# Staging buffers for the down-projection operand loads, and the point at which two further buffers shared with the pair-sum lanes join the rotation

A Trainium2 kernel in Tile, reviewed for correctness before it was run.

## The reference

~~~python
import math
import jax, jax.numpy as jnp
from jax import lax
import numpy as np
D_MODEL = 1024
BATCH = 1
SEQ = 1024
DEPTH = 1
HEAD_DIM = 64
BLOCK = 128
A_Q_HEADS = 16
A_KV_HEADS = 2
A_GROUP = A_Q_HEADS // A_KV_HEADS
A_WINDOW = 128
B_PATTERNS = ((128, 1), (512, 4), (2048, 16))
B_HEADS_PER_GROUP = 8
B_HEADS = B_HEADS_PER_GROUP * len(B_PATTERNS)
A_Q_W = A_Q_HEADS * HEAD_DIM
A_KV_W = A_KV_HEADS * HEAD_DIM
B_W = B_HEADS * HEAD_DIM
B_OUT_W = B_HEADS_PER_GROUP * HEAD_DIM
IN_W = A_Q_W + 2 * A_KV_W + 3 * B_W + 2 * D_MODEL
D_FF = -(-8 * D_MODEL // (3 * 256)) * 256
ROPE_THETA = 10000.0
LN_EPS = 1e-5
DEEPNORM_ALPHA = (2 * DEPTH) ** 0.25
DEEPNORM_BETA = (8 * DEPTH) ** -0.25
NEG_INF = -1e30
kernel_name = "hybrid_swa_sink_dilated_gated_deepnorm_adaln"
def layer_norm(x, g, b):
    xf = x.astype(jnp.float32)
    mu = jnp.mean(xf, axis=-1, keepdims=True)
    xc = xf - mu
    var = jnp.mean(xc * xc, axis=-1, keepdims=True)
    y = xc * lax.rsqrt(var + LN_EPS)
    return (y * g.astype(jnp.float32) + b.astype(jnp.float32)).astype(x.dtype)
def rope(x, positions):
    half = HEAD_DIM // 2
    inv = ROPE_THETA ** (-jnp.arange(half, dtype=jnp.float32) / half)
    ang = positions.astype(jnp.float32)[..., None] * inv
    cos = jnp.cos(ang)[:, :, None, :]
    sin = jnp.sin(ang)[:, :, None, :]
    xf = x.astype(jnp.float32)
    x1, x2 = xf[..., :half], xf[..., half:]
    out = jnp.concatenate([x1 * cos - x2 * sin, x2 * cos + x1 * sin], axis=-1)
    return out.astype(x.dtype)
def banded_window_attention(q, k, v, n_back, sink=None):
    N, T, Hkv, G, dh = q.shape
    nblk = -(-T // BLOCK)
    pad = nblk * BLOCK - T
    qp = jnp.pad(q, ((0, 0), (0, pad), (0, 0), (0, 0), (0, 0)))
    kp = jnp.pad(k, ((0, 0), (BLOCK, pad), (0, 0), (0, 0)))
    vp = jnp.pad(v, ((0, 0), (BLOCK, pad), (0, 0), (0, 0)))
    qb = qp.reshape(N, nblk, BLOCK, Hkv, G, dh)
    kb = kp.reshape(N, nblk + 1, BLOCK, Hkv, dh)
    vb = vp.reshape(N, nblk + 1, BLOCK, Hkv, dh)
    kw = jnp.concatenate([kb[:, :-1], kb[:, 1:]], axis=2)
    vw = jnp.concatenate([vb[:, :-1], vb[:, 1:]], axis=2)
    s = jnp.einsum('nbqhgd,nbkhd->nbhgqk', qb, kw,
                   preferred_element_type=jnp.float32) * (dh ** -0.5)
    qi = jnp.arange(BLOCK)[:, None]
    ki = jnp.arange(2 * BLOCK)[None, :]
    dist = qi + BLOCK - ki
    kpos = jnp.arange(nblk)[:, None, None] * BLOCK + ki[None] - BLOCK
    mask = (dist >= 0) & (dist <= n_back) & (kpos >= 0)
    s = jnp.where(mask[None, :, None, None], s, NEG_INF)
    m = jnp.max(s, axis=-1)
    if sink is not None:
        sk = sink.astype(jnp.float32).reshape(Hkv, G)[None, None, :, :, None]
        m = jnp.maximum(m, sk)
    p = jnp.exp(s - m[..., None])
    denom = jnp.sum(p, axis=-1)
    if sink is not None:
        denom = denom + jnp.exp(sk - m)
    o = jnp.einsum('nbhgqk,nbkhd->nbqhgd', p, vw.astype(jnp.float32))
    denom_t = jnp.moveaxis(denom, -1, 2)
    o = o / denom_t[..., None]
    lse = jnp.moveaxis(m, -1, 2) + jnp.log(denom_t)
    o = o.reshape(N, nblk * BLOCK, Hkv, G, dh)[:, :T]
    lse = lse.reshape(N, nblk * BLOCK, Hkv, G)[:, :T]
    return o.astype(q.dtype), lse
def dilated_attention(q, k, v, window, dilation):
    Bn, T, H, dh = q.shape
    r = dilation
    tsub = -(-T // r)
    pad = tsub * r - T
    def to_strided(t):
        t = jnp.pad(t, ((0, 0), (0, pad), (0, 0), (0, 0)))
        return t.reshape(Bn, tsub, r, H, dh).transpose(0, 2, 1, 3, 4).reshape(Bn * r, tsub, H, dh)
    o, lse = banded_window_attention(to_strided(q)[:, :, :, None], to_strided(k), to_strided(v),
                                     window // r)
    o = o[:, :, :, 0].reshape(Bn, r, tsub, H, dh).transpose(0, 2, 1, 3, 4).reshape(Bn, tsub * r, H, dh)[:, :T]
    lse = lse[:, :, :, 0].reshape(Bn, r, tsub, H).transpose(0, 2, 1, 3).reshape(Bn, tsub * r, H)[:, :T]
    return o, lse
def mixer(u, positions, w_in, sinks, w_branch_a, w_branch_b, w_o):
    Bn, T, _ = u.shape
    proj = jnp.einsum('btd,de->bte', u, w_in)
    sizes = [A_Q_W, A_KV_W, A_KV_W, B_W, B_W, B_W, D_MODEL]
    offs, acc = [], 0
    for s_ in sizes:
        acc += s_
        offs.append(acc)
    qa, ka, va, qb, kb, vb, ga, gb = jnp.split(proj, offs, axis=-1)
    qa = rope(qa.reshape(Bn, T, A_Q_HEADS, HEAD_DIM), positions).reshape(Bn, T, A_KV_HEADS, A_GROUP, HEAD_DIM)
    ka = rope(ka.reshape(Bn, T, A_KV_HEADS, HEAD_DIM), positions)
    va = va.reshape(Bn, T, A_KV_HEADS, HEAD_DIM)
    oa, _ = banded_window_attention(qa, ka, va, A_WINDOW - 1, sinks)
    ya = jnp.einsum('bte,ed->btd', oa.reshape(Bn, T, A_Q_W), w_branch_a)
    qb = rope(qb.reshape(Bn, T, B_HEADS, HEAD_DIM), positions)
    kb = rope(kb.reshape(Bn, T, B_HEADS, HEAD_DIM), positions)
    vb = vb.reshape(Bn, T, B_HEADS, HEAD_DIM)
    outs, lses = [], []
    for g, (window, dil) in enumerate(B_PATTERNS):
        sl = slice(g * B_HEADS_PER_GROUP, (g + 1) * B_HEADS_PER_GROUP)
        o_g, l_g = dilated_attention(qb[:, :, sl], kb[:, :, sl], vb[:, :, sl], window, dil)
        outs.append(o_g)
        lses.append(l_g)
    o_all = jnp.stack(outs).astype(jnp.float32)
    wts = jax.nn.softmax(jnp.stack(lses), axis=0)
    ob = jnp.sum(wts[..., None] * o_all, axis=0).astype(u.dtype)
    yb = jnp.einsum('bte,ed->btd', ob.reshape(Bn, T, B_OUT_W), w_branch_b)
    merged = jax.nn.sigmoid(ga) * ya + jax.nn.sigmoid(gb) * yb
    return jnp.einsum('btd,de->bte', merged, w_o)
def swiglu(u, w_gate_up, w_down):
    h = jnp.einsum('btd,df->btf', u, w_gate_up)
    hg, hu = jnp.split(h, 2, axis=-1)
    return jnp.einsum('btf,fd->btd', jax.nn.silu(hg) * hu, w_down)
def setup_inputs(seed: int = 0) -> dict:
    key = jax.random.key(seed)
    ks = jax.random.split(key, 20)
    f32 = jnp.float32
    nrm = lambda k, shape, scale: jax.random.normal(k, shape, f32) * scale
    x = jax.random.normal(ks[0], (BATCH, SEQ, D_MODEL), f32)
    c = jax.random.normal(ks[1], (BATCH, D_MODEL), f32)
    offset = jax.random.randint(ks[2], (BATCH, 1), 0, 1024, dtype=jnp.int32)
    positions = offset + jnp.arange(SEQ, dtype=jnp.int32)[None, :]
    return {
        "x": x,
        "c": c,
        "positions": positions,
        "w_ada": nrm(ks[3], (DEPTH, D_MODEL, 6 * D_MODEL), 0.1 * D_MODEL ** -0.5),
        "b_ada": nrm(ks[4], (DEPTH, 6 * D_MODEL), 0.01),
        "w_in": nrm(ks[5], (DEPTH, D_MODEL, IN_W), D_MODEL ** -0.5),
        "sinks": nrm(ks[6], (DEPTH, A_Q_HEADS), 1.0),
        "w_branch_a": nrm(ks[7], (DEPTH, A_Q_W, D_MODEL), A_Q_W ** -0.5),
        "w_branch_b": nrm(ks[8], (DEPTH, B_OUT_W, D_MODEL), B_OUT_W ** -0.5),
        "w_o": nrm(ks[9], (DEPTH, D_MODEL, D_MODEL), DEEPNORM_BETA * D_MODEL ** -0.5),
        "ln1_g": 1.0 + nrm(ks[10], (DEPTH, D_MODEL), 0.02),
        "ln1_b": nrm(ks[11], (DEPTH, D_MODEL), 0.02),
        "w_gate_up": nrm(ks[12], (DEPTH, D_MODEL, 2 * D_FF), D_MODEL ** -0.5),
        "w_down": nrm(ks[13], (DEPTH, D_FF, D_MODEL), DEEPNORM_BETA * D_FF ** -0.5),
        "ln2_g": 1.0 + nrm(ks[14], (DEPTH, D_MODEL), 0.02),
        "ln2_b": nrm(ks[15], (DEPTH, D_MODEL), 0.02),
    }
def reference(x, c, positions, w_ada, b_ada, w_in, sinks, w_branch_a, w_branch_b, w_o,
              ln1_g, ln1_b, w_gate_up, w_down, ln2_g, ln2_b):
    c_act = jax.nn.silu(c)
    for l in range(DEPTH):
        mod = (jnp.einsum('bd,de->be', c_act, w_ada[l]) + b_ada[l])[:, None, :]
        shift_m, scale_m, gate_m, shift_f, scale_f, gate_f = jnp.split(mod, 6, axis=-1)
        u = x * (1.0 + scale_m) + shift_m
        y = mixer(u, positions, w_in[l], sinks[l], w_branch_a[l], w_branch_b[l], w_o[l])
        x = layer_norm(DEEPNORM_ALPHA * x + (1.0 + gate_m) * y, ln1_g[l], ln1_b[l])
        u = x * (1.0 + scale_f) + shift_f
        y = swiglu(u, w_gate_up[l], w_down[l])
        x = layer_norm(DEEPNORM_ALPHA * x + (1.0 + gate_f) * y, ln2_g[l], ln2_b[l])
    return x
_drawn_inputs = setup_inputs
def setup_inputs(seed=0):
    import zlib
    import numpy as np
    out = dict(_drawn_inputs(seed))
    spreads = {}
    factors = {'b_ada': 7.675,
     'sinks': 8.0,
     'ln1_g': 2.804,
     'ln1_b': 2.72,
     'ln2_g': 2.873,
     'ln2_b': 2.865}
    for name, (base, spread) in spreads.items():
        noise = np.random.default_rng([zlib.crc32(name.encode()), seed]).standard_normal(out[name].shape)
        drawn = base * np.exp(spread * noise) if base else spread * noise
        out[name] = __import__('jax').numpy.asarray(drawn.astype(out[name].dtype))
    for name, factor in factors.items():
        out[name] = (out[name] * factor).astype(out[name].dtype)
    return out
~~~

## The kernel before

This version deadlocked:

~~~text
DeadlockException: Deadlock detected!
Tile dn_14263 (needed by I-14264, InstDMACopy from kernel.py::1383) is waiting for a slot of tag 'a_raw' of pool 'ev' (bufs=1); all of that tag's slots are held by a_raw_14254.
If the tiles on a line above must be live at the same time, raise bufs= for their tag or give some of them another tag.
  line 1591, in kernel: with tile.TileContext(nc) as tc:
~~~

Parts that the change does not touch are left out, as marked.

~~~python
import math
from contextlib import ExitStack
import numpy as np
import concourse.bass as bass
import concourse.tile as tile
from concourse import mybir
from concourse._compat import with_exitstack
F32 = mybir.dt.float32
F32R = mybir.dt.float32r
I32 = mybir.dt.int32
AF = mybir.ActivationFunctionType
OP = mybir.AluOpType
PSUM = bass.MemoryType.PSUM
DRAM = bass.MemoryType.DRAM
P = 128
T = 1024
D = 1024
KC = D // P
HD = 64
NB = T // P
TH = T // 2
A_PAIRS = 8
B_PAIRS = 4
B_DIL = (1, 4, 16)
D_FF = 2816
NF = D_FF // P
ALPHA = 2.0 ** 0.25
EPS = 1e-5
NEG = -1e30
QS = HD ** -0.5
TWO_PI = (6.28125, 0.0019350051879882812, 3.0199159819567866e-07)
PI_F = 3.1415925
ROUND = 12582912.0
SWAP16 = [(i + 16) % 32 for i in range(32)]
class Weights:
# ... lines 36 to 41 left out
    def send(self):
        while self.sent < min(len(self.jobs) if self.limit is None else self.limit, len(self.done) + self.ahead):
            raw = self.pool.tile([P, 512], F32, name="w_raw", tag="w_raw", bufs=self.ahead)
# ... lines 45 to 52 left out
    def step(self):
# ... lines 54 to 60 left out
        if dest is None:
            hi, lo = [self.pool.tile([P, 512], F32R, name=s, tag=s, bufs=4) for s in ("w_hi", "w_lo")]
# ... lines 63 to 79 left out
PRODUCTS = ("b11", "b21", "t2", "t1", "t3", "b22", "t4")
class Pairs:
# ... lines 82 to 84 left out
    def load(self, p):
        self.raws[p] = [self.pool.tile([P, T], F32, name=f"r{s + 1}", bufs=2) for s in range(2)]
        for s in range(2):
            self.nc.sync.dma_start(self.raws[p][s], self.source(p, s))
    def first_load(self, p):
        self.first[p] = []
        for h in (H0, H1):
            raw = self.wpool.tile([P, TH], F32, name="w_raw", tag="w_raw", bufs=3)
            self.nc.sync.dma_start(raw, self.source(p, 0)[:, h])
            self.first[p].append(raw)
    def add(self, p, step, own=None):
        r1, r2 = self.raws[p]
        tt = self.nc.gpsimd.tensor_tensor
        if step == 0:
            self.sums[p] = own or [self.pool.tile([P, TH], F32, name=n, bufs=1) for n in ("s1", "s2")]
# ... lines 100 to 112 left out
    def split(self, p, i):
        hi, lo = [self.wpool.tile([P, 512], F32R, name=s, tag=s, bufs=4) for s in ("w_hi", "w_lo")]
# ... lines 115 to 119 left out
def decoder_layer(ctx: ExitStack, tc: tile.TileContext, I, out, dbg=None):
    nc = tc.nc
    dbg = dbg or {}
    const = ctx.enter_context(tc.tile_pool(name="const", bufs=1))
    wpool = ctx.enter_context(tc.tile_pool(name="wpool", bufs=2))
    bigu = ctx.enter_context(tc.tile_pool(name="bigu", bufs=8))
    dram = ctx.enter_context(tc.tile_pool(name="dram", bufs=1, space=DRAM))
    ctx.enter_context(tc.manual_schedule())
    c_raw = const.tile([P, KC], F32, name="c_raw")
    nc.sync.dma_start(c_raw, I["c"])
    b_pp = const.tile([P, 48], F32, name="b_pp")
    ident = const.tile([P, P], F32, name="ident")
    nc.scalar.dma_start(ident, I["k_ident"])
    ones_r = const.tile([P, P], F32R, name="ones")
# ... lines 134 to 137 left out
    c_act = const.tile([P, KC], F32, name="c_act")
# ... lines 139 to 142 left out
    def wide(name, pool, parts=((0, 0), (0, 1), (1, 0), (1, 1))):
        ts = {(s, t, k): pool.tile([P, 4, TH], F32R, name=f"{name}{s}{t}{k}", tag="big")
# ... lines 145 to 147 left out
    mods_all = const.tile([P, KC, 2], F32, name="mods")
# ... lines 149 to 155 left out
    EARLY = 3
# ... lines 157 to 168 left out
    EARLY_PAIRS = 4
# ... lines 170 to 175 left out
    def pair_dest(store, key, pool, name):
        def dest():
            if key not in store:
                store[key] = [pools[pool(key)].tile([P, 2, D], F32R, name=name, tag="big"), 0]
# ... lines 180 to 189 left out
    tab = ph1.enter_context(tc.tile_pool(name="tab", bufs=1, side="right"))
    ps_pj = ph1.enter_context(tc.tile_pool(name="ps_pj", bufs=2, space=PSUM))
    ps_s = ph1.enter_context(tc.tile_pool(name="ps_s", bufs=2, space=PSUM))
    ps_t = ph1.enter_context(tc.tile_pool(name="ps_t", bufs=2, space=PSUM))
    ps_o = ph1.enter_context(tc.tile_pool(name="ps_o", bufs=2, space=PSUM))
    cos_t = tab.tile([P, T], F32, name="cos_t")
    sin_t = tab.tile([P, T], F32, name="sin_t")
    mask = tab.tile([P, 3, P], F32, name="mask")
    mask_c = tab.tile([P, P], F32, name="mask_c")
    sinks = tab.tile([P, 16], F32, name="sinks")
    nsinks = tab.tile([P, 16], F32, name="nsinks")
    freq = tab.tile([P, 3], F32, name="freq")
    oa_d = dram.tile([A_PAIRS, P, T], F32, name="oa_d")
    ob_d = dram.tile([B_PAIRS, P, T], F32, name="ob_d")
    ga_d = dram.tile([2 * KC, P, T], F32, name="ga_d")
    t_d = dram.tile([4, 4, P, TH], F32, name="t_d")
    st_d = dram.tile([B_PAIRS, 3, 2, 2, T], F32, name="st_d")
    wt_d = dram.tile([B_PAIRS, 3, 2, T], F32, name="wt_d")
    wa_d = dram.tile([A_PAIRS, 2, T], F32, name="wa_d")
    h_d = dram.tile([NF, P, T], F32, name="h_d")
    hs_d = dram.tile([NF // 2, 4, P, TH], F32, name="hs_d")
    wt2_d = dram.tile([NF // 2, 4, P, TH], F32, name="wt2_d")
    early = {}
    early_src = [*range(EARLY), 46 + early_gate_dc]
    NE = len(early_src)
    with tc.tile_pool(name="pro", bufs=2) as pro:
        one = pro.tile([P, P], F32, name="one", bufs=1)
# ... lines 217 to 219 left out
        def fetch(j):
            wa_t[j] = pro.tile([P, 2, D], F32, name="wa", bufs=4)
            xt_t[j] = pro.tile([P, T], F32, name="xt", bufs=4)
# ... lines 223 to 228 left out
        HEAD = slice(0, 2 * P), slice(2 * P, T)
        def fetch_early(e, *parts):
            if e not in raw_t:
                raw_t[e] = pro.tile([P, T], F32, name="e_raw", bufs=NE)
# ... lines 233 to 248 left out
        diag = pro.tile([P, KC, P], F32, name="diag", bufs=1)
# ... lines 250 to 253 left out
        c_all = pro.tile([P, D], F32, name="c_all", bufs=1)
        pc = [ps_t.tile([P, TH], F32, name="pt") for _ in range(2)]
        def keep_warm(n):
            junk = ps_o.tile([P, TH], F32, name="po")
# ... lines 258 to 264 left out
        def ada_sum(j, ss=(0, 1)):
            if j == 0:
                nc.vector.tensor_scalar(b_pp[:, 8:16], b_pp[:, 8:16], 1.0, None, op0=OP.add)
                raw = pro.tile([P, 2], F32, name="mod_raw", bufs=1)
# ... lines 269 to 276 left out
        def modulate(j, ts=(0, 1)):
            mod = mod_t[j]
            if j not in low_t:
                low_t[j] = pro.tile([P, T], F32, name="ut", bufs=2)
# ... lines 281 to 343 left out
        def early_high(j, part=None):
            if j not in early_w:
                pair = [pro.tile([P, T], F32R, name=s, bufs=NE) for s in ("e_hi", "e_lo")]
# ... lines 347 to 349 left out
                early[j] = [pool.tile([P, TH], F32, name=("pj", "s", "po", "pt")[j]) for _ in range(2)]
# ... lines 351 to 410 left out
    att = ph1.enter_context(tc.tile_pool(name="att", bufs=2, side="right", reuse_waits="tile"))
# ... lines 412 to 435 left out
    def project(e, evacuate):
# ... lines 437 to 442 left out
        ps = [ps_pj.tile([P, TH], F32, name="pj") for _ in range(2)]
# ... lines 444 to 452 left out
    def rotary(e, r, then):
        res = att.tile([P, T], F32, name="o", bufs=4) if e == 2 else att.tile([P, T], F32, name="r", bufs=1)
        def evacuate(t, ps):
            a = att.tile([P, TH], F32, name="ra", bufs=2)
            b = att.tile([P, TH], F32, name="rb", bufs=2)
# ... lines 458 to 466 left out
    LO, HI = slice(0, 64), slice(64, 128)
    def q_stacks(e, r, box):
        def stack(res, h):
            own, other = ((LO, HI), (HI, LO))[h]
            q = att.tile([P, T], F32R, name="qs", bufs=4)
# ... lines 472 to 478 left out
    def k_stacks(e, r, box):
        def stack(res, h):
            own, other = ((LO, HI), (HI, LO))[h]
            kh = att.tile([P, T], F32R, name="kh", bufs=4)
            kl = att.tile([P, T], F32R, name="kl", bufs=4)
# ... lines 484 to 493 left out
    def values(e, r, box):
        vt = att.tile([P, T], F32, name="vt", bufs=1)
        box["v"] = v = att.tile([P, NB, P], F32, name="v", bufs=2)
        def turn(h):
            pt = ps_t.tile([P, 4, P], F32, name="pt")
# ... lines 499 to 507 left out
    def scores(un, qr):
        box, prev, st = un["box"], un["prev"], un["st"]
        probs = att.tile([P, 2, 2, 2, P], F32, name="probs", bufs=2)
        un["probs", qr] = probs
        khs, kls = (box["kh"], box["kl"]) if "kv" not in un else ([kv_a["kh"][un["kv"]]] * 2, [kv_a["kl"][un["kv"]]] * 2)
        pss = [ps_s.tile([P, 2, 2, P], F32, name="s") for _ in range(2)]
# ... lines 514 to 540 left out
    def turn_probs(un, qr):
        probs, half = un.pop(("probs", qr)), qr // 2
        if qr % 2 == 0:
            un["pts", half] = att.tile([P, 2, 8, P], F32, name="ptsb", bufs=2)
# ... lines 545 to 547 left out
        for h in range(2):
            if not (h and together):
                pt = ps_t.tile([P, 4, P], F32, name="pt")
# ... lines 551 to 557 left out
    def weigh(un, half):
# ... lines 559 to 565 left out
        po = ps_o.tile([P, TH], F32, name="po")
        pts = un.pop(("pts", half))
        if half == 0:
            un["o"] = att.tile([P, T], F32, name="o", bufs=4)
# ... lines 570 to 580 left out
    def send_stats(un):
        p, g = un["b"]
        pt = ps_t.tile([P, 4, P], F32, name="pt")
        nc.tensor.transpose(pt[:32, 0, :], un["st"].rearrange("p a h b -> p (a h b)"), ident)
        sr = att.tile([32, P], F32, name="sr", bufs=2)
# ... lines 586 to 588 left out
    def keep_sums(un):
        p, st = un["a"], un["st"]
        es = att.tile([P, 2, NB], F32, name="es", bufs=2)
# ... lines 592 to 596 left out
    def send_sums(p):
        es = sums.pop(("es", p))
        pt = ps_t.tile([P, 4, P], F32, name="pt")
        nc.tensor.transpose(pt[:16, 0, :], es.rearrange("p h b -> p (h b)"), ident)
        sr = att.tile([32, P], F32, name="sr", bufs=2)
        nc.vector.tensor_copy(sr[:16], pt[:16, 0, :])
        (nc.gpsimd if p == A_PAIRS - 1 else nc.sync).dma_start(wa_d[p].rearrange("h (b q) -> (h b) q", q=P), sr[:16])
    def fetch_bcast(key, src):
        last = key in [(B_PAIRS - 1, g) for g in range(3)]
        wb = att.tile([P, T], F32, name="vt" if last else "wb", bufs=1)
# ... lines 607 to 615 left out
    def combine_load(p):
        buf = att.tile([P, T], F32, name="cst", bufs=1)
# ... lines 618 to 672 left out
    def stream():
        for n, un in enumerate(units):
# ... lines 675 to 685 left out
            if n == 0:
                g = att.tile([P, T], F32, name="wb", bufs=1)
                yield from project(46 + lead_gate_dc, lambda t, ps: act_sigmoid(g[:, t * TH:(t + 1) * TH], ps))
                nc.sync.dma_start(ga_d[lead_gate_dc], g)
        for dc in tail_gates:
            last = dc == tail_gates[-1]
            g = att.tile([P, T], F32, name="vt" if last else "r", bufs=1)
# ... lines 693 to 733 left out
    def input_sums(k, c, i):
        cols = slice(c * 256, (c + 1) * 256)
        if i == 0:
            sums["x", c] = buf = att.tile([P, T], F32, name=("cst", "wb")[c], bufs=1)
# ... lines 738 to 754 left out
    LEAD = 6
# ... lines 756 to 758 left out
    g_early = att.tile([P, T], F32, name="cst", bufs=1)
# ... lines 760 to 764 left out
    for s in range(len(subs) + 2):
# ... lines 766 to 769 left out
        if s < len(subs):
            un, qr = subs[s]
            if qr == 0:
                un["st"] = att.tile([P, 2, 2, NB], F32, name="st", bufs=3)
# ... lines 774 to 800 left out
    misc = ctx.enter_context(tc.tile_pool(name="misc", bufs=1, side="right", reuse_waits="tile"))
    gp_ctx = ExitStack()
    gp = gp_ctx.enter_context(tc.tile_pool(name="gp", bufs=1, side="right", reuse_waits="tile"))
    pools["low"] = low = ctx.enter_context(tc.tile_pool(name="low", bufs=6, reuse_waits="tile"))
    ph2b = ExitStack()
    mix = ph2b.enter_context(tc.tile_pool(name="mix", bufs=2, reuse_waits="tile"))
    ps2x = ExitStack()
    ps_2 = ps2x.enter_context(tc.tile_pool(name="ps_2", bufs=8, space=PSUM, reuse_waits="tile"))
    o_src = [oa_d[p] for p in range(A_PAIRS)] + [ob_d[p] for p in range(B_PAIRS)]
    o_raws, o_sent, o_made = [], [0], [0]
    def send_parts(upto):
        while o_sent[0] < min(upto, len(o_src)) and len(o_raws) < 2:
            raw = mix.tile([P, T], F32, name="o_raw", bufs=2)
# ... lines 814 to 817 left out
    def o_part(pool):
# ... lines 819 to 822 left out
        hl = pool.tile([P, 2, T], F32R, name="o_hl", tag="big")
# ... lines 824 to 827 left out
    def fetch_last():
        wb = mix.tile([P, T], F32, name="gt", bufs=2)
# ... lines 830 to 832 left out
    shsc = misc.tile([P, 2, KC], F32, name="shsc")
    def ada_steps():
        for m in (2, 3, 4):
            acc = mix.tile([P, T], F32, name="acc", bufs=1)
            raws = {}
            for k in range(KC + 1):
                if k < KC:
                    raws[k] = mix.tile([P, T], F32, name="a_raw", bufs=2)
# ... lines 841 to 847 left out
            if m == 2:
                gt = mix.tile([P, T], F32, name="gate2", bufs=1)
                nc.sync.dma_start(gt, I["b_ada"][:, m * D:(m + 1) * D].to_broadcast([P, D]))
                hl = [mix.tile([P, T], F32R, name="a_hl", tag="a_raw", bufs=2) for _ in range(2)]
# ... lines 852 to 854 left out
                for t in range(2):
                    s = slice(t * TH, (t + 1) * TH)
                    ps = ps_2.tile([P, TH], F32, name="p2")
# ... lines 858 to 862 left out
            else:
                ps = ps_2.tile([P, TH], F32, name="p2")
# ... lines 865 to 871 left out
    B = {}
    def operand(name, pool):
        B[name] = [pool.tile([P, 4, TH], F32R, name=f"{name}{s}", tag="big") for s in ("h", "l")]
# ... lines 875 to 894 left out
    T_AT = {"t1": 0, "t3": 1, "t4": 2, "t2": 3}
    t_todo = [(name, k) for name in ("t2", "t1", "t3", "t4") for k in (0, 2)]
    t_raw = []
    def load_sums(pool, tag, n):
        for _ in range(n):
            name, k = t_todo.pop(0)
            raw = pool.tile([P, 2, TH], F32, name="xs", tag=tag, bufs=2)
# ... lines 902 to 925 left out
    def early_gate(p):
        gated[p] = mix.tile([P, TH], F32, name="gy", tag="half", bufs=4)
# ... lines 928 to 942 left out
    for n in range(2 * EARLY_PAIRS):
        p, i = divmod(n, 2)
        acc.setdefault(p, []).append(ps_2.tile([P, TH], F32, name="p2"))
# ... lines 946 to 963 left out
    def gate_pair(p, i, x, ps, g):
        first, second = gate_pairs[p]
        if i == 0:
            g["c11"] = mix.tile([P, TH], F32, name="gy", tag="half", bufs=4)
# ... lines 968 to 971 left out
        elif i == 2:
            g["gt"] = mix.tile([P, T], F32, name="gt", bufs=2)
            nc.scalar.activation(g["gt"][:, H0], x, AF.Copy)
        elif i == 3:
            g["sx"] = gp.tile([P, T], F32, name="sx", bufs=1)
# ... lines 977 to 989 left out
    for p in range(len(gate_pairs)):
        ps = dict(zip("ab", acc[p])) if p in acc else {}
        g, last = {}, p == len(gate_pairs) - 1
        for i in range(7):
# ... lines 994 to 997 left out
            if bank not in ps:
                ps[bank] = ps_2.tile([P, TH], F32, name="p2")
# ... lines 1000 to 1023 left out
    zp = ctx.enter_context(tc.tile_pool(name="zp", bufs=2, side="right", reuse_waits="tile"))
    merged = [zp.tile([P, 4, T], F32, name="zt", tag="zt") for _ in range(2)]
    def mrg(dc, t):
        return merged[dc // 4][:, dc % 4, t * TH:(t + 1) * TH]
    def fetch_gate(i):
        if KC <= i < len(steps):
            gts[i] = mix.tile([P, T], F32, name="gt", bufs=2)
            nc.sync.dma_start(gts[i], ga_d[i - KC])
    def merge(b, dc, t, ps, g):
# ... lines 1033 to 1038 left out
        else:
            tmp = mix.tile([P, TH], F32, name="gy", tag="half", bufs=4)
# ... lines 1041 to 1049 left out
    for i, (b, dc) in enumerate(steps):
# ... lines 1051 to 1053 left out
        ps = [ps_2.tile([P, TH], F32, name="p2") for _ in range(2)]
# ... lines 1055 to 1083 left out
    def norm_params(n):
        gb = misc.tile([P, 2, D], F32, name="gb", tag="gb")
# ... lines 1086 to 1089 left out
    def half_stats(tb, eh):
        if tb not in bst:
            bst[tb] = misc.tile([P, 2, 6], F32, name="bst", bufs=3)
        nc.vector.bn_stats(bst[tb][:, eh], zrow(tb)[:, eh * 512:(eh + 1) * 512])
    def moments(tb):
        mv = misc.tile([P, 2], F32, name="bmv", bufs=3)
        nc.vector.bn_aggr(mv, bst.pop(tb))
        rs = misc.tile([P, 2], F32, name="brs", bufs=3)
# ... lines 1098 to 1120 left out
    zt = [zp.tile([P, 4, T], F32, name="zt", tag="zt") for _ in range(2)]
# ... lines 1122 to 1127 left out
    def fetch_x(tb, eh, pool):
        xr_t[tb, eh] = pool.tile([P, 512], F32, name="xr", tag="half" if eh == 0 else "r", bufs=XB[eh])
        nc.sync.dma_start(xr_t[tb, eh], I["x"][tb * P:(tb + 1) * P, eh * 512:(eh + 1) * 512])
    def fetch_pair(tb, tag):
        pair = mix.tile([P, T], F32, name="xr2", tag=tag, bufs=2)
# ... lines 1133 to 1138 left out
    banks = [ps_2.tile([P, TH], F32, name="p2") for _ in range(NB)]
# ... lines 1140 to 1156 left out
    gx = ctx.enter_context(tc.tile_pool(name="gx", bufs=2, side="right", reuse_waits="tile"))
    x2_ctx = ExitStack()
    x2p = x2_ctx.enter_context(tc.tile_pool(name="x2p", bufs=1, side="right", reuse_waits="tile"))
    ps_f = ctx.enter_context(tc.tile_pool(name="ps_f", bufs=6, space=PSUM, reuse_waits="tile"))
    ps_x = ctx.enter_context(tc.tile_pool(name="ps_x", bufs=2, space=PSUM, reuse_waits="tile"))
    lnpp = misc.tile([P, 2, KC], F32, name="lnpp")
# ... lines 1163 to 1171 left out
    def gain(tb, eh, gb1):
        c = slice(eh * 512, (eh + 1) * 512)
        z = zrow(tb)[:, c]
        nc.vector.tensor_tensor(z, z, gb1[:, 0, c], op=OP.mult)
        nc.vector.tensor_tensor(z, z, gb1[:, 1, c], op=OP.add)
    def turned(dst, t, dc):
        px = ps_x.tile([P, 4, P], F32, name="px")
        for i in range(4):
            nc.tensor.transpose(px[:, i, :], zt[t][:, i, dc * P:(dc + 1) * P], ident)
        nc.scalar.activation(dst, px.rearrange("p a b -> p (a b)"), AF.Identity,
                             bias=lnpp[:, 1, dc:dc + 1], scale=lnpp[:, 0, dc:dc + 1])
    raw11 = low.tile([P, 4, TH], F32, name="raw11", tag="big")
    raw21 = x2p.tile([P, 4, TH], F32, name="raw21")
    def early_input(dc):
        name, raw, k = ("b11", raw11, dc) if dc < 4 else ("b21", raw21, dc - 4)
        if name not in B:
            operand(name, bigu)
        turned(raw[:, k], 0, dc)
        split_to(name, k, raw[:, k], nc.gpsimd)
    gu = Pairs(nc, gx, wpool, lambda p, s: I["w_gate_up"][s * NF + p])
    INPUT_AT = {4: (7,), 5: (3, 5, 7), 6: (3, 5, 7), 7: (3,)}
    spare = misc.tile([P, 4, TH], F32, name="spare", tag="gb")
    input_dc = iter(range(KC))
    fetch_x(0, 1, x2p)
    fetch_x(1, 1, x2p)
    for tb in range(NB):
        half_stats(tb, 0)
        ps = ps_f.tile([P, TH], F32, name="pf")
        for k in range(KC):
            mac(ps, m_blk(k, tb), w_late[k // 2](k % 2), k == 0, k == KC - 1)
            if k in INPUT_AT.get(tb, ()):
                early_input(next(input_dc))
        residual(ps, tb, 1)
        if tb + 2 < NB:
            fetch_x(tb + 2, 1, x2p)
        half_stats(tb, 1)
        normalize(tb)
        if tb in (1, 2):
            gu.load(tb - 1)
            for step in range(3):
                gu.add(tb - 1, step, [spare[:, 1], gx.tile([P, TH], F32, name="s3", bufs=1)] if tb == 2 and step == 0 else None)
        if tb in (3, 4):
            gu.split(tb - 3, 0)
            gu.split(tb - 3, 1)
            gu.add(tb - 3, 3)
        if tb == 5:
            gu.first_load(2)
    acc = {}
    for name, pool in (("t2", bigu), ("t1", bigu), ("t3", low), ("b22", low)):
        operand(name, pool)
    raw_t2 = low.tile([P, 4, TH], F32, name="raw_t2", tag="big")
    late, gated = {}, {}
    def late_input(k):
        r12, r22 = [spare[:, 2 + i] if k == 3 else x2p.tile([P, TH], F32, name="r", tag="r", bufs=6) for i in range(2)]
        turned(r12, 1, k)
        turned(r22, 1, k + 4)
        late[k] = r12, r22
        nc.vector.tensor_tensor(raw11[:, k], r12, raw11[:, k], op=OP.subtract)
        nc.vector.tensor_tensor(raw_t2[:, k], r22, raw11[:, k], op=OP.subtract)
        nc.vector.tensor_tensor(r12, r22, r12, op=OP.subtract)
    def late_rest(name, ks=range(4)):
        if name not in B:
            operand(name, low)
        for k in ks:
            r12, r22 = late[k]
            split_to(name, k, {"t2": raw_t2[:, k], "t1": raw11[:, k], "t3": r12, "b22": r22, "t4": raw21[:, k]}[name])
    def early_gate(p):
        gated[p] = spare[:, 0] if p == 1 else wpool.tile([P, TH], F32, name="w_raw", tag="w_raw", bufs=3)
        nc.scalar.activation(gated[p], acc[p][0], AF.Copy)
        nc.vector.tensor_tensor(gated[p], gated[p], acc[p].pop(1), op=OP.add)
    opening = [(p, i) for p in range(EARLY_PAIRS) for i in range(2)] + [(0, 2), (0, 3), (0, 4)]
    for n, (p, i) in enumerate(opening[:-3]):
        acc.setdefault(p, []).append(ps_f.tile([P, TH], F32, name="pf"))
        product(gu, acc[p][i], i, True, (lambda: late_input(n - 1)) if 1 <= n <= 4 else None)
        if 1 <= n <= 4:
            late_rest("t1", (n - 1,))
            late_rest("t2", (n - 1,))
        if n:
            gu.split(*opening[n + 3])
        if n in (2, 4, 6):
            early_gate(n // 2 - 1)
        if n == 2:
            gu.first_load(3)
        if n == 5:
            late_rest("t3")
        if n == 6:
            late_rest("b22")
        if n == 7:
            for k in range(4):
                nc.vector.tensor_tensor(raw21[:, k], raw21[:, k], raw_t2[:, k], op=OP.subtract)
    jobs = [(p, i) for p in range(NF) for i in range(2 if p < EARLY_PAIRS else 0, 7)]
    prepared = [3]
    def g_prepare(upto):
        while prepared[0] < min(upto, len(jobs)):
            p, i = jobs[prepared[0]]
            if i == 5 and p > 1:
                gu.add(p, 3)
            gu.split(p, i)
            prepared[0] += 1
    def last_ada():
        acc5 = misc.tile([P, T], F32, name="gate5", bufs=1)
        for k in range(KC):
            raw = ev.tile([P, T], F32, name="a_raw", bufs=1)
            nc.scalar.dma_start(raw, I["w_ada"][k * P:(k + 1) * P, 5 * D:])
            yield
            yield
            yield
            if k == 0:
                nc.vector.tensor_scalar(acc5, raw, c_act[:, 0:1], None, op0=OP.mult)
            else:
                nc.vector.scalar_tensor_tensor(acc5, raw, c_act[:, k:k + 1], acc5, op0=OP.mult, op1=OP.add)
            yield
        hl = [ev.tile([P, T], F32R, name=n, tag=n, bufs=1) for n in ("a_raw", "a_lo")]
        split(*hl, acc5)
        yield
        nc.sync.dma_start(acc5, I["b_ada"][:, 5 * D:].to_broadcast([P, D]))
        yield
        for t in range(2):
            s = slice(t * TH, (t + 1) * TH)
            ps = ps_x.tile([P, TH], F32, name="px")
            for x in range(2):
                nc.tensor.matmul(ps, ones_r, hl[x][:, s], start=x == 0, stop=x == 1)
            nc.vector.tensor_tensor(acc5[:, s], ps, acc5[:, s], op=OP.add)
        nc.vector.tensor_scalar(acc5, acc5, 1.0, None, op0=OP.add)
        gates[5] = acc5
    ada = last_ada()
    NP = NF // 2
    ORDER = (0, 1, 2, 3, 5, 4, 6)
    sets = [(kind, j) for kind in "wh" for j in range(NP)]
    def sum_set(kind, j, x, y):
        queue = nc.gpsimd if (kind, j) == ("h", NP - 1) else nc.scalar
        for i, halves in enumerate((x, y)):
            f = 2 * j + i
            src = I["w_down"][f * P:(f + 1) * P, :] if kind == "w" else h_d[f]
            for t in range(2):
                queue.dma_start(halves[t], src[:, t * TH:(t + 1) * TH])
        for _ in range(5):
            yield
        (x0, x1), (y0, y1) = x, y
        tt = nc.vector.tensor_tensor
        while not granted():
            yield
        if kind == "w":
            tt(x0, x1, x0, op=OP.subtract)
            tt(x1, y1, x1, op=OP.subtract)
            yield
            while not granted():
                yield
            tt(y1, y1, x0, op=OP.subtract)
            tt(y0, y0, y1, op=OP.subtract)
        else:
            tt(y1, x1, y1, op=OP.add)
            tt(x1, x0, x1, op=OP.subtract)
            yield
            while not granted():
                yield
            tt(x0, y1, x0, op=OP.subtract)
            tt(y0, y0, x0, op=OP.subtract)
        yield
        yield
        for i, tile in enumerate((x0, x1, y0, y1)):
            nc.sync.dma_start((wt2_d if kind == "w" else hs_d)[j, i], tile)
        for _ in range(5):
            yield
    lanes, slot = [None] * 3, [False]
    def granted():
        free, slot[0] = slot[0], False
        return free
    def lane_tiles(lane):
        if lane == 0:
            tiles = [wpool.tile([P, TH], F32, name="w_raw", tag="w_raw", bufs=3) for _ in range(3)]
            tiles.append(gx.tile([P, TH], F32, name="s3", bufs=1))
            return tiles[:2], tiles[2:]
        if lane == 1:
            tiles = [ev.tile([P, T], F32, name=n, tag=n, bufs=1) for n in ("a_raw", "a_lo")]
        else:
            gb = misc.tile([P, 2, D], F32, name="gb", tag="gb")
            tiles = [gb[:, 0], gb[:, 1]]
        return [[x[:, H0], x[:, H1]] for x in tiles]
    def sums_ahead(p, i):
        slot[0] = p == NF or i in (0, 5, 6)
        for lane, first in enumerate(((4, 0), (8, 0), (4, 3))):
            if lanes[lane] and next(lanes[lane], "end") == "end":
                lanes[lane] = None
            if (not lanes[lane] and (p, i) > first and p < (20, NF + 1, 19)[lane] and sets
                    and (sets[0][0] == "w" or 2 * sets[0][1] + 1 < p - (p < NF and i < 3))):
                lanes[lane] = sum_set(*sets.pop(0), *lane_tiles(lane))
                next(lanes[lane])
    dn_raw, dn_op, loaded = {}, {}, [0]
    DN = 7 * NP
    raw_places = ["r2", "r1"] * 2
    def raw_place(u):
        if u == 12:
            raw_places[:0] = ["w_hi", "w_lo"] * 2
        if u == 28:
            raw_places[:0] = ["a_raw", "a_lo"]
        place = raw_places.pop(0)
        raw_places.append(place)
        if place[0] == "w":
            return [wpool.tile([P, 512], F32, name="dnw", tag=place, bufs=4) for _ in range(2)]
        pool, bufs = (gx, 2) if place[0] == "r" else (ev, 1)
        raw = pool.tile([P, 2, TH], F32, name="dn", tag=place, bufs=bufs)
        return [raw[:, 0], raw[:, 1], raw]
    def dn_load(upto):
        while loaded[0] < min(upto, DN):
            u = loaded[0]
            loaded[0] += 1
            i, j = ORDER[u // NP], u % NP
            raw = dn_raw[u] = raw_place(u)
            f = 2 * j + (i in (1, 5, 6))
            rows = slice(f * P, (f + 1) * P)
            nc.sync.dma_start(raw[0], {0: h_d[f][:, H0], 1: h_d[f][:, H0], 2: hs_d[j, 0], 3: hs_d[j, 3], 4: hs_d[j, 1],
                                          5: hs_d[j, 2], 6: h_d[f][:, H1]}[i])
            nc.sync.dma_start(raw[1], {0: I["w_down"][rows, H0], 1: I["w_down"][rows, H0], 2: wt2_d[j, 3], 3: wt2_d[j, 0],
                                          4: wt2_d[j, 1], 5: I["w_down"][rows, H1], 6: wt2_d[j, 2]}[i])
    def dn_prepare(upto, ahead):
        while len(dn_op) < min(upto, DN):
            u = len(dn_op)
            dn_load(u + 1)
            op = dn_op[u] = pools["bigu" if u % 14 < 8 else "low"].tile([P, 2, 2, TH], F32R, name="dn", tag="big")
            raw = dn_raw.pop(u)
            if len(raw) == 3:
                split(op[:, 0], op[:, 1], raw[2])
            else:
                for i in range(2):
                    split(op[:, 0, i], op[:, 1, i], raw[i])
            dn_load(u + 1 + ahead)
    n = 0
    for p in range(NF):
        ps = dict(zip("ab", acc.pop(p))) if p in acc else {}
        if p == 1:
            x2_ctx.close()
            ev = ctx.enter_context(tc.tile_pool(name="ev", bufs=1, side="right", reuse_waits="tile"))
        s, g = {}, [None, None]
        def kept(name):
            if p:
                return ev.tile([P, TH], F32, name=name, bufs=4 if name == "g" else 1)
            return x2p.tile([P, TH], F32, name="r", tag="r", bufs=6)
        for i in range(7):
            if (p, i) in jobs:
                g_prepare(n + 3)
            if (p, i) == (0, 5):
                early_gate(3)
            bank = "abacaca"[i]
            if bank not in ps and (p, i) in jobs:
                ps[bank] = ps_f.tile([P, TH], F32, name="pf")
            if (p, i) in jobs:
                product(gu, ps[bank], i, i in (0, 1, 3))
                n += 1
            x = ps.get(bank)
            if i in (0, 2):
                g[i // 2] = gated.get(p) if i == 0 else None
                if not g[i // 2]:
                    g[i // 2] = kept("g")
                    nc.scalar.activation(g[i // 2], x, AF.Copy)
            if (p, i) == (0, 2):
                g_prepare(4)
                late_rest("t4")
            if i in (3, 4):
                s[i] = kept(f"c{i}")
                nc.scalar.activation(s[i], x, AF.Copy)
            if i in (1, 5):
                t = i // 5
                if t or p not in gated:
                    nc.vector.tensor_tensor(g[t], g[t], x, op=OP.add)
                if t or p:
                    nc.scalar.activation(g[t], g[t], AF.Silu)
            if i == 4:
                nc.gpsimd.tensor_tensor(s[4], s[4], s[3], op=OP.add)
            if i == 6:
                nc.vector.tensor_tensor(g[0], g[0], x, op=OP.mult)
                nc.vector.tensor_tensor(g[1], g[1], s[4], op=OP.mult)
                for t in range(2):
                    nc.sync.dma_start(h_d[p][:, t * TH:(t + 1) * TH], g[t])
            if (p, i) == (0, 4):
                nc.scalar.activation(g[0], g[0], AF.Silu)
            if p + 1 < NF:
                if i == 5 and p + 2 < NF:
                    gu.load(p + 2)
                if i in (2, 3, 4) and p:
                    gu.add(p + 1, i - 2)
            else:
                if i == 0:
                    dn_load(2)
                if i >= 3:
                    dn_prepare(2 * i - 4, 4)
            sums_ahead(p, i)
            if p > 1:
                next(ada, None)
    gb1 = norm_params(1)
    GAINS = {(n, (2 if n == 3 else 3) + t * (1 if n == 3 else 2)): (t + n // 2 * 4, (n + 1) // 2 % 2) for n in range(4) for t in range(4)}
    def dn_add(tb, eh, ps, first):
        es = slice(eh * 512, (eh + 1) * 512)
        z = zrow(tb)[:, es]
        tmp = ev.tile([P, TH], F32, name="g", bufs=4)
        nc.vector.tensor_tensor(tmp, ps, gates[5][:, es], op=OP.mult)
        nc.vector.scalar_tensor_tensor(z, z, ALPHA if first else 1.0, tmp, op0=OP.mult, op1=OP.add)
    def dn_mac(ps, u, t, first, last):
        op, c = dn_op[u], slice(t * P, (t + 1) * P)
        for n, (x, y) in enumerate(((0, 0), (0, 1), (1, 0))):
            nc.tensor.matmul(ps, op[:, x, 0, c], op[:, y, 1], start=first and n == 0, stop=last and n == 2,
                             skip_group_check=True)
    st8 = gx.tile([P, TH], F32, name="s3", bufs=1)
    for tb in range(NB):
        bst[tb] = st8[:, tb * 12:(tb + 1) * 12].rearrange("p (a b) -> p a b", a=2)
    bank_a = [ps_f.tile([P, TH], F32, name="pf") for _ in range(4)]
    bank, norms = None, []
    def norm_steps():
        norms[:] = [x for x in norms if next(x, "end") != "end"]
    for n, i in enumerate(ORDER[:-1]):
        if i in (1, 3):
            bank = [(ps_f, ps_x)[t // 2].tile([P, TH], F32, name=("pf", "px")[t // 2]) for t in range(4)]
        ps = bank if i % 2 else bank_a
        tb0, eh, first = {0: (0, 0, True), 1: (0, 0, False), 2: (0, 1, True), 3: (4, 1, True), 4: (4, 1, False),
                          5: (0, 1, False)}[i]
        shared = NP - 3 if i in (3, 4) else NP
        for j in range(shared):
            u = n * NP + j
            dn_prepare(u + 13, 9)
            for t in range(4):
                dn_mac(ps[t], u, t, i in (0, 1, 3) and j == 0, j == NP - 1)
            sums_ahead(NF, 1)
            norm_steps()
            if (n, j) in GAINS:
                gain(*GAINS[n, j], gb1)
            if (n, j) == (4, 9):
                gb2 = norm_params(2)
            if i == 4 and j in (2, 4, 6):
                norms.append(norm_shared(j // 2 - 1, gb2, out))
                norm_steps()
        for t in range(4):
            for j in range(shared, NP):
                dn_mac(ps[t], n * NP + j, t, i in (0, 1, 3) and j == 0, j == NP - 1)
            dn_add(tb0 + t, eh, ps[t], first)
            if not first:
                half_stats(tb0 + t, eh)
            if shared < NP:
                dn_prepare(n * NP + 21 + min(t, 1), 9)
                norm_steps()
                if (i, t) == (4, 0):
                    norms.append(norm_shared(3, gb2, out))
    for t in range(4):
        for j in range(NP):
            dn_mac(bank_a[t], 6 * NP + j, t, False, j == NP - 1)
        if t in (0, 3):
            norm_steps()
        dn_add(4 + t, 0, bank_a[t], True)
        half_stats(4 + t, 0)
        if t == 3:
            norm_quick(7, gb2, out)
        else:
            x = norm_shared(4 + t, gb2, out)
            next(x)
            next(x)
            norm_steps()
            norms.append(x)
def _chunks(w, kc):
    n = w.shape[1] // P
    return np.ascontiguousarray(w.reshape(kc, P, n, P).transpose(2, 1, 0, 3).reshape(n, P, kc * P))
def _layout(a):
    x = a["x"][0]
    w_in = a["w_in"][0]
    half = np.arange(HD // 2)
    perm = np.concatenate([half[:16], half[:16] + 32, half[16:], half[16:] + 32])
    def rot(w):
        return w.reshape(D, -1, HD)[:, :, perm].reshape(D, -1)
    qa, ka, va, qb, kb, vb, ga, gb = np.split(w_in, np.cumsum([1024, 128, 128, 1536, 1536, 1536, 1024]), axis=1)
    cols = []
    for p in range(B_PAIRS):
        for g in range(3):
            c = slice(g * 512 + p * P, g * 512 + (p + 1) * P)
            cols += [rot(kb[:, c]), vb[:, c], rot(qb[:, c])]
    cols += [rot(qa[:, :P]), va, rot(ka), rot(qa[:, P:]), ga, gb]
    wa = a["w_ada"][0]
    wb = a["w_branch_a"][0]
    i = np.arange(P)[:, None]
    j = np.arange(P)[None, :]
    cur, strict, incl = i >= j, j > i, j >= i
    bias = lambda m: np.where(m, 0.0, NEG).astype(np.float32)
    lane = np.arange(P) % HD
    fi = 16 * (lane // 32) + lane % 16
    freq = np.stack([(10000.0 ** (-fi / 32.0)), np.where(lane % 32 < 16, -1.0, 1.0),
                     np.full(P, np.pi / 2)], 1).astype(np.float32)
    f = np.ascontiguousarray
    return {
        "x": x,
        "xT": f(x.T.reshape(KC, P, T)),
        "c": f(a["c"][0].reshape(KC, P).T),
        "positions": a["positions"],
# ... lines 1561 to 1579 left out
def kernel(**inputs):
# ... lines 1581 to 1585 left out
    for name, a in arrays.items():
        a = np.ascontiguousarray(a)
        feed[f"in_{name}"] = a
        aps[name] = nc.dram_tensor(f"in_{name}", a.shape, mybir.dt.from_np(a.dtype), kind="ExternalInput").ap()
    out = nc.dram_tensor("out", (T, D), F32, kind="ExternalOutput").ap()
# ... lines 1591 to 1595 left out
~~~

## The change

The down projection streams 77 operand units through a rotation of staging buffers: the feed-forward pool's `r1`/`r2`, then the weight pool's `w_hi`/`w_lo`, then `a_raw`/`a_lo`. The last two are also used by lane 1 of the background sums that fill `hs_d` and `wt2_d`. The change lets them join at unit 36 instead of unit 28, so that the last background set has finished with them before an operand load takes them.

~~~diff
--- before.py
+++ after.py
@@ -1362,9 +1362,9 @@
     raw_places = ["r2", "r1"] * 2
     def raw_place(u):
         if u == 12:
             raw_places[:0] = ["w_hi", "w_lo"] * 2
-        if u == 28:
+        if u == 36:
             raw_places[:0] = ["a_raw", "a_lo"]
         place = raw_places.pop(0)
         raw_places.append(place)
         if place[0] == "w":
~~~

## The check

The check is the build for the chip, then a run in the instruction-level simulator with its race detector on. The run must end, and the outputs must be finite and agree with the reference within bounds. The ways it can end:

A. it passes
B. a data race: two accesses to the same memory (SBUF, PSUM or DRAM) that nothing orders, a PSUM bank conflict among them
C. a semaphore race: a wait that different increments can meet, or an increment or clear that is not ordered with a wait and can change what the wait sees
D. deadlock or hang: instructions wait on each other for ever, whether the build finds the cycle, the simulator stops, or the run times out
E. NaN or inf turns up in an output or on the way
F. wrong values: finite, but they differ from the reference by more than the check allows
G. a read of memory that was never written or still holds another tile's data, or an access out of bounds
H. the build refuses the kernel: no space, an operand or instruction that the hardware rules do not allow, or a check of the builder such as low-precision accumulation
I. the chip stops the program with an error

## The review, before the run

**When lane 1 holds `a_raw`.** A set that starts at `sums_ahead` call s asks for its first grant at s+5. It stores two calls after its second grant and ends five calls after that. Slots are open for `i in (0, 5, 6)`, and always once `p == NF`.

Counting calls as 7p+i, lane 1 runs w5 from 57, w8 from 75, h0 from 90, h3 from 104, h5 from 118 and h8 from 132. It then runs h9 from 146 and h10 from 160. Lanes 0 and 2 stop at their limits on `p`. Call 160 is down-loop iteration m=6 (n=0, j=6).

The old message agrees. `a_raw_14254`, `a_lo`, four DMAs, an op tile, two split instructions and then `dn_14263` are exactly the ids from m=6 to the load of unit 28 at m=7. The h10 stores sit behind that load on the sync queue, which made the cycle.

**Slot order after the change.** h10 starts at m=6, is granted at m=11 and m=12, and stores at m=14. `dn_prepare(u + 13, 9)` leaves units up to m+21 loaded, so unit 36 is loaded at m=15 and unit 37 at m=16. Both follow the stores in the sync queue, so this cycle is gone. Unit 35 would still have been too early.

**Units 28 to 35 with eight places.** Unit v takes the place of v-8, whose split comes two iterations later. The split runs off the sync queue, its raw is already loaded, and its op slot needs only earlier matmuls. Units 20 to 27 wait in the same way, and the old build got past them. From unit 36 there are ten places and the previous holder is already split. No new cycle found.

**Op slots.** Eight in `bigu` plus six in `low` give fourteen. Op m+12 reuses the slot of op m-2, whose matmuls are already issued. The shared tail at n=3 also fits: op 53 follows op 39. Safe.

**Shapes.** `a_raw` as `[P, 2, TH]` has the same bytes as `[P, T]`. Safe.

**DRAM operands: the least trusted place.** Removing the slot wait does not order the data. For n=2 (`ORDER[2]` is 2) unit u=22+j loads `2: hs_d[j, 0]`, so unit 32 needs `hs_d[10, 0]`. Unit 32 is loaded when m+21 reaches 32, at m=11.

Its writer is the h10 set: `nc.sync.dma_start((wt2_d if kind == "w" else hs_d)[j, i], tile)`, emitted at m=14. The read is traced three iterations before the only write. Tile orders accesses as traced, so it makes the store wait for the read (WAR) and gives the load no wait on the store.

At m=11 the first pair of h10 subtractions is only being issued, so the load fetches bytes nobody has written. The simulator holds NaN there. If no check stops the run first, the split puts it into op 32, and the n=2 matmuls at j=10 carry it into four `bank_a` banks and on to `z`, the norm and `out`.

Other `hs_d` reads are in time. Unit 31 needs h9, stored at call 155 (m=1), and is loaded at m=10. The next h10 use is unit 43 (`hs_d[10, 3]`), loaded at m=22. All `wt2_d` sets are stored long before. `h_d[21]` is written at (21, 6) and first read by unit 21 at m=0.

**Races.** The early read and the late write are ordered, in the wrong direction, so a race detector has nothing to report. PSUM banks and semaphores are Tile's and are untouched.

The fault is a read of unwritten DRAM. With NaN fill it should show as a non-finite value, though the tool could name it an uninitialised read. If internal DRAM were zeroed, wrong values would result.

A 4%, B 2%, C 1%, D 8%, E 52%, F 6%, G 25%, H 1%, I 1%

Forecast: E

## The result

The version produced NaN or inf.

~~~text
NonfiniteError: hs_d_118 has 65536 nan elements, 100%
~~~

## The repair

A later version passed the same check. Against the failing version:

~~~diff
--- before.py
+++ after.py
@@ -1347,19 +1347,19 @@
         else:
             gb = misc.tile([P, 2, D], F32, name="gb", tag="gb")
             tiles = [gb[:, 0], gb[:, 1]]
         return [[x[:, H0], x[:, H1]] for x in tiles]
     def sums_ahead(p, i):
         slot[0] = p == NF or i in (0, 5, 6)
         for lane, first in enumerate(((4, 0), (8, 0), (4, 3))):
             if lanes[lane] and next(lanes[lane], "end") == "end":
                 lanes[lane] = None
-            if (not lanes[lane] and (p, i) > first and p < (20, NF + 1, 19)[lane] and sets
+            if (not lanes[lane] and (p, i) > first and p < (21, NF + 1, 19)[lane] and sets
                     and (sets[0][0] == "w" or 2 * sets[0][1] + 1 < p - (p < NF and i < 3))):
                 lanes[lane] = sum_set(*sets.pop(0), *lane_tiles(lane))
                 next(lanes[lane])
     dn_raw, dn_op, loaded = {}, {}, [0]
     DN = 7 * NP
     raw_places = ["r2", "r1"] * 2
     def raw_place(u):
         if u == 12:
             raw_places[:0] = ["w_hi", "w_lo"] * 2
@@ -1484,19 +1484,19 @@
         ps = bank if i % 2 else bank_a
         tb0, eh, first = {0: (0, 0, True), 1: (0, 0, False), 2: (0, 1, True), 3: (4, 1, True), 4: (4, 1, False),
                           5: (0, 1, False)}[i]
         shared = NP - 3 if i in (3, 4) else NP
         for j in range(shared):
             u = n * NP + j
             dn_prepare(u + 13, 9)
             for t in range(4):
                 dn_mac(ps[t], u, t, i in (0, 1, 3) and j == 0, j == NP - 1)
-            sums_ahead(NF, 1)
+            sums_ahead(NF, u)
             norm_steps()
             if (n, j) in GAINS:
                 gain(*GAINS[n, j], gb1)
             if (n, j) == (4, 9):
                 gb2 = norm_params(2)
             if i == 4 and j in (2, 4, 6):
                 norms.append(norm_shared(j // 2 - 1, gb2, out))
                 norm_steps()
         for t in range(4):
~~~

## Which parts matter

Each of these was run through the same check:

- only the part of the repair at lines 1356 to 1356 (from `if (not lanes[lane] and (p, i) > first and p < (20, NF + 1, 19)[lane] `) of the failing version: passed the check
- only the part of the repair at lines 1493 to 1493 (from `sums_ahead(NF, 1)`) of the failing version: produced NaN or inf, as before

## Why

**The fault.** The last background set, h10, is stored to `hs_d[10]` after a down-projection load has already read it. The printed code allows an exact count.

Number the calls of `sums_ahead` as 7p+i. The down loop's iteration m is then call 154+m. A set that starts at call s asks for its first grant at s+5, stores two calls after its second grant, and ends five calls after that.

- Lane 0 ends h7 at call 139, which is (19, 6). For h9 the guard `2 * sets[0][1] + 1 < p - (p < NF and i < 3)` reads 19 < 19, so nothing starts. From call 140 on, `p < (20, NF + 1, 19)[lane]` shuts lane 0.
- Lane 2 ends h6 at call 140, past its limit of 19.
- Lane 1 alone remains, busy with h8 until call 146. It starts h9 there, gets grants at 152 and 153, stores at 155 and ends at 160, which is m=6.
- h10 starts at m=6, is granted at m=11 and m=12, and stores at m=14.

The reader is unit 32: n=2, j=10, with `2: hs_d[j, 0]`. The call `dn_prepare(u + 13, 9)` at iteration m of the first three passes loads units up to m+21, so unit 32 is loaded at m=11. That load is traced three iterations before the only write of `hs_d[10, 0]`.

Tile orders accesses as traced, so the store waits for the load and the load waits for no store of that slice. The simulator fills unwritten memory with NaN. One `[P, TH]` slice is 128 × 512 = 65536 elements, which matches "65536 nan elements, 100%".

**How the change relates.** Moving `if u == 28:` to 36 keeps units 28 to 35 away from `a_raw` and `a_lo` while h10 holds them. It removes the slot cycle but does not move h10's stores. The early read follows from code that the change left alone; the old build stopped on the deadlock first.

**The repair.** Raising lane 0's limit from 20 to 21 is enough, as the run of that part alone shows. Lane 0 can now start h9 at call 143, (20, 3), where 19 < 20 holds. Lane 1 is then free from call 146.

h10 needs 21 < p, so it cannot start before p equals `NF`. Lane 1 starts it at call 154, which is m=0. Its grants come at m=5 and m=6, and its stores at m=8. Unit 32's load at m=11 is now traced after the store, so Tile gives it a real read-after-write wait. This cures the fault and does not merely silence the check.

`sums_ahead(NF, u)` has nothing to do with it. With p equal to `NF` the slot is always open, `(p, i) > first` holds for any i, and `p < NF and i < 3` is false. The run with this line alone still gave NaN.

The value 36 still matters after the repair. Unit 28 would be loaded at m=7, ahead of h10's stores at m=8 on the same sync queue, so 28 should bring the old cycle back (not run).

**Not settled.** The message names the DRAM tile only, without index or reading instruction. That the slice is `hs_d[10, 0]` and the reader unit 32 comes from the count; by it, every other `hs_d` load is traced after its store.

## On a chip

Yes: by the code, the load is ordered before the only store of its bytes, so a chip would feed whatever the DRAM tile held into the n=2 matmuls and so into the output. Nothing shown says what those bytes are, so finite wrong values are as possible there as a NaN, and nothing shown says that an error would point at the cause (not run).

## The review in hindsight

The forecast and the cause were right. The deciding step was to leave the slots aside and ask about data: "Removing the slot wait does not order the data." The review then set the load of unit 32 at m=11 against the store at m=14 and saw that trace order makes this a WAR.

It noted that "Lanes 0 and 2 stop at their limits on `p`" but did not go on to say that lane 0's limit is what leaves h9 to lane 1, which then cannot start h10 before m=6. That is the line the repair changes.

Two details are off and harmless. "Unit v takes the place of v-8, whose split comes two iterations later" should say one: unit v is loaded just after op v-9 is prepared. The "first pair of h10 subtractions" is an add and a subtract, `tt(y1, x1, y1, op=OP.add)` then `tt(x1, x0, x1, op=OP.subtract)`.

## What to carry to other kernels

When a deadlock over a buffer is cured by moving the waiter, check the data as well: find where in trace order the DRAM slice is stored and where it is loaded. Automatic dependencies follow trace order, so a load traced before its producer gets no wait on it, and the producer waits for the load. For background work on lanes, count the call at which the last item stores and compare it with the trip of its first prefetched read; one lane's start limit can shift that by several trips.
